# A change to a kernel

A Trainium2 kernel in Tile. Each change is traced through the code before it is run; then its result is given, and at the end why.

## The inputs

From the reference program:

~~~python
D_MODEL = 1024
BATCH = 1
SEQ = 1024
DEPTH = 1
PLE_DIM = 256
ATT_HEADS = 8
ATT_KV_HEADS = 2
HEAD_DIM = 64
ATT_WIDTH = ATT_HEADS * HEAD_DIM
KV_WIDTH = ATT_KV_HEADS * HEAD_DIM
WINDOW = 128
BLOCK_Q = 128
ROPE_THETA = 10000.0
RWKV_HEADS = 8
RWKV_HEAD = 64
RWKV_WIDTH = RWKV_HEADS * RWKV_HEAD
DECAY_LORA = 64
AAA_LORA = 64
GATE_LORA = 128
RWKV_GN_EPS = 64e-5
ATT_COLS = ATT_WIDTH + 2 * KV_WIDTH
SHIFT_COLS = 3 * RWKV_WIDTH + DECAY_LORA + AAA_LORA + GATE_LORA
GATE_COLS = 2 * D_MODEL
IN_WIDTH = ATT_COLS + SHIFT_COLS + GATE_COLS
N_GROUPS = 4
EXPERTS_PER_GROUP = 8
N_EXPERTS = N_GROUPS * EXPERTS_PER_GROUP
TOP_K = 2
D_EXPERT = 512
MOE_BLOCK = 256
NORM_EPS = 1e-6
NEG_INF = -1e30
kernel_name = "hybrid_swa_rwkv7_hiermoe_block"
~~~

The reference program's inputs, by name, type and shape:

~~~text
x: float32 [1, 1024, 1024]
p: float32 [1, 1, 1024, 256]
positions: int32 [1, 1024]
ln_mix: float32 [1, 1024]
w_in: float32 [1, 1024, 4608]
mu_shift: float32 [1, 1792]
w0: float32 [1, 512]
w_decay_up: float32 [1, 64, 512]
a0: float32 [1, 512]
w_aaa_up: float32 [1, 64, 512]
w_gate_up: float32 [1, 128, 512]
k_k: float32 [1, 512]
k_a: float32 [1, 512]
r_k: float32 [1, 512]
ln_x_w: float32 [1, 512]
ln_x_b: float32 [1, 512]
sinks: float32 [1, 8]
w_branch_att: float32 [1, 512, 1024]
w_branch_rwkv: float32 [1, 512, 1024]
w_out: float32 [1, 1024, 1024]
ln_moe: float32 [1, 1024]
w_group: float32 [1, 1024, 4]
b_group: float32 [1, 4]
w_expert: float32 [1, 1024, 32]
b_expert: float32 [1, 32]
w_gate_e: float32 [1, 32, 1024, 512]
w_up_e: float32 [1, 32, 1024, 512]
w_down_e: float32 [1, 32, 512, 1024]
ln_ple: float32 [1, 1024]
w_ple_gate: float32 [1, 1024, 1024]
w_ple_proj: float32 [1, 256, 1024]
ln_final: float32 [1024]
~~~

## The kernel

This version passes the check below. Parts that the changes do not touch are left out, as marked.

~~~python
import math
from contextlib import ExitStack
from itertools import chain
import concourse.bass as bass
import concourse.tile as tile
from concourse import mybir
from concourse._compat import with_exitstack
F32 = mybir.dt.float32
F32R = mybir.dt.float32r
I32 = mybir.dt.int32
U32 = mybir.dt.uint32
AF = mybir.ActivationFunctionType
ALU = mybir.AluOpType
AX = mybir.AxisListType
PSUM = bass.MemoryType.PSUM
DRAM = bass.MemoryType.DRAM
S = 1024
D = 1024
NT = 8
NE = 32
CAP = 96
NRAW1, EPLE = 37, 10
NOV = 22
F_FR, F_PR, F_CH, F_INV = 2, 1, 2, 2
DE = 512
VEC = {}
_o = 0
for _n, _c in (("ln_mix", 8), ("mu", 14), ("a0", 4), ("k_k", 4), ("k_a", 4), ("r_k", 4),
               ("ln_x_w", 4), ("ln_x_b", 4), ("ln_ple", 8), ("ln_moe", 8)):
    VEC[_n] = slice(_o, _o + _c)
    _o += _c
NV = _o
CA = {}
_o = 0
for _n, _c in (("ident", 128), ("msk", 128), ("offm", 64), ("offt", 64), ("dm", 64), ("ind2", 2), ("i16", 256), ("tri", 128),
               ("bones", 128), ("band", 256), ("invf", 32)):
    CA[_n] = slice(_o, _o + _c)
    _o += _c
NCA = _o
CB = {}
_o = 0
for _n, _c in (("ident", 128), ("stri", 128), ("ones", 128), ("iota", 128), ("tok", 8),
               ("desc4", 4), ("desc8", 8), ("ecap", 10), ("jrow", NOV)):
    CB[_n] = slice(_o, _o + _c)
    _o += _c
NCB = _o
def _splits(c, bits, n):
    out = []
    for _ in range(n):
        m, e = math.frexp(c)
        q = math.floor(m * (1 << bits))
        p = math.ldexp(q, e - bits)
        out.append(p)
        c -= p
    return out
class Kern:
    def __init__(self, tc, a):
        self.tc, self.nc, self.a = tc, tc.nc, a
    def mm(self, out, l, r, start=True, stop=True, skip=False):
        return self.nc.tensor.matmul(out, l, r, start=start, stop=stop, skip_group_check=skip)
    def tr(self, out, in_):
        k = in_.shape[0]
        return self.nc.tensor.transpose(out, in_, self.ident[:k, :k])
    def ptile(self, tag="w", bufs=None):
        return self.ps.tile([128, 512], F32, name="ps_" + tag, tag="py" if tag == "mm2" else tag, bufs=bufs or self.psb[tag])
    def blk(self, z, name, dt=F32):
        pool, n = self.big[z]
        return pool.tile([128, 4096], dt, name=name, tag="b" + z, bufs=n)
    def split_into(self, hi, lo, raw):
        self.nc.scalar.activation(hi, raw, AF.Copy)
        self.nc.vector.tensor_sub(lo, raw, hi.bitcast(F32))
    def split(self, raw, n, tag, bufs=2, shape=None):
        nc = self.nc
        shp = list(raw.shape)
        wh = self.wp.tile(shp, F32R, name=tag + "h", tag=tag + "h", bufs=bufs)
        wl = self.wp.tile(shp, F32R, name=tag + "l", tag=tag + "l", bufs=bufs)
        nc.scalar.activation(wh, raw, AF.Copy)
        nc.vector.tensor_sub(wl, raw, wh.bitcast(F32))
        return wh, wl
    def stage_a_load(self, xp):
        self.xs = []
        for t in range(8):
            x = xp.tile([128, D], F32, name="x", bufs=8)
            self.nc.sync.dma_start(x, self.a["x"][t * 128:(t + 1) * 128, :])
            self.xs.append(x)
    def stage_a(self, xp, hh, hl, hf):
        nc = self.nc
        xs = self.xs[hf * 4:hf * 4 + 4]
        for x in xs:
            r = self.rms_rstd(xp, x, "rs")
            nc.vector.tensor_scalar(x, x, r, None, op0=ALU.mult)
        sl = slice(hf * 512, hf * 512 + 512)
        for k in range(8):
            p = self.ptile(("w", "c", "py")[k % 3])
            for i in range(4):
                self.tr(p[:, i * 128:(i + 1) * 128], xs[i][:, k * 128:(k + 1) * 128])
            g = self.vec[:, VEC["ln_mix"]][:, k:k + 1]
            nc.scalar.activation(hh[k][:, sl], p, AF.Copy, scale=g)
            nc.vector.scalar_tensor_tensor(hl[k][:, sl], p, g, hh[k][:, sl].bitcast(F32),
                                           op0=ALU.mult, op1=ALU.subtract)
    def gemm_steps(self, p, wh, wl, hh, hl, hf, nk):
        sl = slice(hf * 512, hf * 512 + 512)
        for k in range(nk):
            self.mm(p, wh[:, k, :], hh[k][:, sl], start=(k == 0), stop=False)
            self.mm(p, wh[:, k, :], hl[k][:, sl], start=False, stop=False)
            self.mm(p, wl[:, k, :], hh[k][:, sl], start=False, stop=(k == nk - 1))
            yield
    def chunk_gemm(self, wh, wl, hh, hl, hf, nk=8, tag="mm"):
        p = self.ptile(tag)
        for _ in self.gemm_steps(p, wh, wl, hh, hl, hf, nk):
            pass
        return p
    def w_cols(self, w, c0, n=128, nk=8):
        raw = self.wp.tile([128, 8, 128], F32, name="raw", tag="raw", bufs=2)
        v = raw[:, :nk, :n]
        self.nc.sync.dma_start(v, w.rearrange("(k p) n -> p k n", p=128)[:, :, c0:c0 + n])
        return v
    def w_chunks(self, w, c0, c1, nk=8):
        for c in range(c0 // 128, c1 // 128):
            wh, wl = self.split(self.w_cols(w, c * 128, nk=nk), 128, "w")
            yield c, wh, wl
    def stage_b_rwkv(self, hh, hl):
        nc = self.nc
        for c, wh, wl in self.w_chunks(self.a["w_in"], 768, 2560):
            rc = c - 6
            mu = self.vec[:, VEC["mu"]][:, rc:rc + 1]
            om = self.omu[:, rc:rc + 1]
            for hf in range(2):
                p = self.chunk_gemm(wh, wl, hh, hl, hf)
                t1 = self.ep.tile([128, 512], F32, name="t1", tag="ep", bufs=3)
                nc.scalar.activation(t1, p, AF.Copy, scale=om)
                zs = t1
                if hf == 0:
                    nc.vector.tensor_copy(self.zlast[:, rc:rc + 1], p[:, 511:512])
                else:
                    nc.vector.scalar_tensor_tensor(zs[:, 0:1], self.zlast[:, rc:rc + 1], mu, t1[:, 0:1],
                                                   op0=ALU.mult, op1=ALU.add)
                nc.vector.scalar_tensor_tensor(zs[:, 1:512], p[:, 0:511], mu, t1[:, 1:512],
                                               op0=ALU.mult, op1=ALU.add)
                nc.sync.dma_start(self.zT[rc, :, hf * 512:hf * 512 + 512], zs)
    def qkv_out(self, c, hf, p):
        t1 = self.ep.tile([128, 512], F32, name="t1", tag="ep", bufs=3)
        self.nc.scalar.activation(t1, p, AF.Copy)
        self.nc.sync.dma_start(self.qkvd[c, :, hf * 512:hf * 512 + 512], t1)
    def stage_b_qkv(self, hh, hl, c0):
        for c, wh, wl in self.w_chunks(self.a["w_in"], c0 * 128, 768):
            for hf in range(2):
                self.qkv_out(c, hf, self.chunk_gemm(wh, wl, hh, hl, hf))
    def stage_b_gates(self, hh, hl):
        nc = self.nc
        get = lambda c: self.split(self.w_cols(self.a["w_in"], c * 128), 128, "w")
        nxt = get(20)
        for c in range(20, 36):
            wh, wl = nxt
            if c + 1 < 36:
                nxt = get(c + 1)
            for hf in range(2):
                p = self.ptile("mm")
                yield from self.gemm_steps(p, wh, wl, hh, hl, hf, 8)
                t1 = self.ep.tile([128, 512], F32, name="t1", tag="ep", bufs=3)
                nc.scalar.activation(t1, p, AF.Tanh, scale=0.5)
                nc.vector.tensor_scalar(t1, t1, 0.5, 0.5, op0=ALU.mult, op1=ALU.add)
                nc.sync.dma_start(self.gT[c - 20, :, hf * 512:hf * 512 + 512], t1)
    def fill(self, n):
        for _ in range(n):
            next(self.filler, None)
    def rope_tables(self, pool):
        nc = self.nc
        MAGIC = 12582912.0
        n = 256
        pi = pool.tile([128, 8], I32, name="pos_i")
        nc.sync.dma_start(pi, self.a["positions"].rearrange("(t p) -> p t", p=128))
        pf = pool.tile([128, 8], F32, name="pos_f")
        nc.vector.tensor_copy(pf, pi)
        r = pool.tile([128, 8, 32], F32, name="rp_r")
        k = pool.tile([128, 8, 32], F32, name="rp_k")
        kh = pool.tile([128, 8, 32], F32, name="rp_kh")
        invf = self.ca[:, CA["invf"]]
        nc.vector.tensor_tensor(r, pf[:, :, None].to_broadcast([128, 8, 32]),
                                invf[:, None, :].to_broadcast([128, 8, 32]), op=ALU.mult)
        two_pi = 2 * math.pi
        nc.vector.tensor_scalar(k, r, 1.0 / two_pi, MAGIC, op0=ALU.mult, op1=ALU.add)
# ... lines 183 to 197 left out
    def att_block(self, n, ap):
# ... lines 199 to 202 left out
        def rope(p, nh, dst_add):
            v = p.rearrange("p (h s f) -> p h s f", h=nh, s=2)
            ra = ap.tile([128, 8, 2, 32], F32, name="ra", bufs=1)[:, :nh]
            rb = ap.tile([128, 8, 2, 32], F32, name="rb", bufs=1)[:, :nh]
            nc.vector.tensor_tensor(ra, v, cos[:, None, None, :].to_broadcast([128, nh, 2, 32]), op=ALU.mult)
            for s in range(2):
                nc.vector.tensor_tensor(rb[:, :, s, :], v[:, :, 1 - s, :],
                                        cs[:, n, 1 + s, None, :].to_broadcast([128, nh, 32]), op=ALU.mult)
            dst_add(ra, rb)
        qkv = ap.tile([128, 6, 128], F32, name="qkv", bufs=2)
# ... lines 213 to 216 left out
        qr = ap.tile([128, 512], F32, name="qr", bufs=1)
# ... lines 218 to 222 left out
        kr = ap.tile([128, 2, 2, 64], F32, name="kr", bufs=1)
        def kadd(ra, rb):
            f = lambda t: t.rearrange("p h s f -> p h (s f)")[:, :, None, :].to_broadcast([128, 2, 2, 64])
            nc.vector.tensor_add(kr, f(ra), f(rb))
        rope(pk[:, 0:128], 2, kadd)
        V = ap.tile([128, 128], F32, name="V", bufs=3)
# ... lines 229 to 232 left out
        qT = ap.tile([128, 4, 128], F32, name="qT", bufs=2)
# ... lines 234 to 237 left out
        kT = ap.tile([128, 2, 128], F32, name="kT", bufs=3)
# ... lines 239 to 242 left out
        sm = ap.tile([128, 4, 2, 256], F32, name="sm", bufs=1)
        mx = ap.tile([128, 8], F32, name="mx", bufs=2)
        band = self.ca[:, CA["band"]][:, 256 - nk:]
        for jj in range(2):
            for par in range(2):
# ... lines 248 to 250 left out
                for j2 in range(2):
                    j = jj * 2 + j2
                    for hi, b in enumerate(halves):
                        self.mm(pv[:, j2, hi * 128:(hi + 1) * 128], qT[rows, j, :], self.kvs[n - 1 + b][0][rows, jj, :])
                dst = sm[:, jj * 2:jj * 2 + 2, par, :nk]
                nc.vector.scalar_tensor_tensor(dst, pv, 0.125, band[:, None, :].to_broadcast([128, 2, nk]),
# ... lines 257 to 259 left out
        nm = ap.tile([128, 8], F32, name="nm", bufs=2)
        nc.vector.tensor_max(nm, mx, self.sinks)
        se = ap.tile([128, 8], F32, name="se", bufs=2)
# ... lines 263 to 265 left out
        den = ap.tile([128, 8], F32, name="den", bufs=2)
# ... lines 267 to 271 left out
        py = self.ptile("py")
# ... lines 273 to 275 left out
        for j in range(4):
            pp = self.ptile("w")
            for par in range(2):
                for hi in range(len(halves)):
                    self.tr(pp[:, par * nk + hi * 128:par * nk + hi * 128 + 128],
                            sm[:, j, par, hi * 128:(hi + 1) * 128])
            PT = ap.tile([128, 512], F32, name="PT", bufs=2)
            if j % 2:
# ... lines 284 to 287 left out
            for par in range(2):
                for hi, b in enumerate(halves):
                    self.mm(py[par * 64:par * 64 + 64, j * 128:(j + 1) * 128],
                            self.kvs[n - 1 + b][1][:, g * 64:(g + 1) * 64],
                            PT[:, par * nk + hi * 128:par * nk + hi * 128 + 128],
                            start=(hi == 0), stop=(hi == len(halves) - 1))
        yT = ap.tile([128, 4, 128], F32, name="yT", bufs=1)
        nc.scalar.activation(yT.rearrange("p a b -> p (a b)"), py, AF.Copy)
        nc.sync.dma_start(self.yaT.rearrange("c p t -> p c t")[:, :, tok], yT)
    def rwkv_front(self, b, rp):
# ... lines 298 to 300 left out
        zr = rp.tile([128, 14, 128], F32, name="zr", bufs=1)
        nc.sync.dma_start(zr, self.zT.rearrange("c p t -> p c t")[:, :, tok])
        vs = rp.tile([128, 4, 2, 64], F32, name="vs", bufs=1)
# ... lines 304 to 308 left out
        f = lambda n: rp.tile([128, 4, 128], F32, name=n, tag="f", bufs=5)
        flat = lambda t: t.rearrange("p a b -> p (a b)")
        bc = lambda n: self.vec[:, VEC[n]][:, :, None].to_broadcast([128, 4, 128])
        xw = rp.tile([128, 128], F32, name="xw", bufs=1)
# ... lines 313 to 328 left out
        ex = rp.tile([128, 4, 2, 65], F32, name="ex", bufs=1)
        ei = rp.tile([128, 4, 2, 64], F32, name="ei", bufs=1)
# ... lines 331 to 334 left out
        el = rp.tile([128, 4, 2, 1], F32, name="el", bufs=3)
# ... lines 336 to 341 left out
        nn = rp.tile([128, 8], F32, name="nn", bufs=2)
# ... lines 343 to 365 left out
        bk = rp.tile([128, 4, 2, 2, 64], F32, name="bk", bufs=1)
        stk = rp.tile([128, 4, 2, 2, 128], F32, name="stk", bufs=2)
# ... lines 368 to 381 left out
        bonus = rp.tile([128, 4, 128], F32, name="bonus", bufs=2)
        nc.vector.tensor_tensor(bonus, p.rearrange("p (a b) -> p a b", a=4), v, op=ALU.mult)
        st["bonus"] = bonus
        xg = rp.tile([128, 128], F32, name="xg", bufs=2)
# ... lines 386 to 389 left out
    def rwkv_pairs(self, b, st, rp):
        nc = self.nc
        bk, stk = st["bk"], st["stk"]
        ab = rp.tile([128, 2, 4, 128], F32, name="ab", bufs=2)
# ... lines 394 to 410 left out
        x = rp.tile([128, 2, 4, 64], F32, name="xd", tag="f", bufs=5)
        nc.vector.tensor_tensor(x, ab[:, :, :, 0:64], self.ca[:, CA["dm"]][:, None, None, :].to_broadcast([128, 2, 4, 64]),
                                op=ALU.mult)
        xc = rp.tile([128, 8, 16], F32, name="xc", bufs=1)
        nc.vector.tensor_reduce(xc, x.rearrange("p c j (q t) -> p (c j) t q", q=4), op=ALU.add, axis=AX.X)
        nc.sync.dma_start(dA.rearrange("cj p t -> p cj t"), xc)
        sa = rp.tile([64, 16, 16], F32, name="sa", bufs=1)
        nc.sync.dma_start(sa, dA.rearrange("cj (q s) t -> (cj q) s t", q=8))
        T = rp.tile([64, 2, 16, 16], F32, name="T16", bufs=1)
        tmp = rp.tile([64, 128], F32, name="sub", bufs=1)
# ... lines 421 to 430 left out
        dc = rp.tile([128, 16, 16], F32, name="dc", bufs=1)
        nc.sync.dma_start(dc, dT.rearrange("z cj p t -> p (z cj) t"))
        st["dc"] = dc
    def rwkv_tokmajor(self, b, st, rp):
# ... lines 435 to 437 left out
        for c in range(2):
# ... lines 439 to 441 left out
            t = rp.tile([128, 4, 128], F32, name="bkt", bufs=3)
# ... lines 443 to 445 left out
        svu = [rp.tile([128, 4, 2, 64], F32, name="svu", bufs=4) for _ in range(2)]
# ... lines 447 to 454 left out
    def rwkv_inverse(self, b, st, rp):
# ... lines 456 to 461 left out
        n = lambda name: rp.tile(shp, F32, name=name, tag="td", bufs=4)
# ... lines 463 to 474 left out
        for i in range(3):
# ... lines 476 to 479 left out
            x = n("x") if i < 2 else rp.tile(shp, F32, name="tt", bufs=2)
# ... lines 481 to 483 left out
    def rwkv_chunk(self, b, c, st, nxt, rp):
# ... lines 485 to 487 left out
            st["py"] = [self.ptile("py") for _ in range(2)]
# ... lines 489 to 503 left out
        zs = rp.tile([128, 4, 64], F32, name="zs", bufs=2)
# ... lines 505 to 512 left out
        if not last:
# ... lines 514 to 519 left out
            fc = rp.tile([128, 4, 1], F32, name="fc", bufs=2)
            nc.gpsimd.tensor_tensor(fc, el[:, :, c], eln, op=ALU.mult)
            tmp = rp.tile([128, 4, 64], F32, name="tmp", bufs=2)
# ... lines 523 to 530 left out
    def rwkv_out(self, b, st, rp):
        nc = self.nc
        fy = [p[:, :256].rearrange("p (a v) -> p a v", a=4) for p in st["py"]]
        g = lambda n: rp.tile([128, 4, 128], F32, name=n, tag="g", bufs=2)
        st8 = rp.tile([128, 8], F32, name="st8", bufs=2)
# ... lines 536 to 544 left out
        vr = rp.tile([128, 8], F32, name="vr", bufs=2)
# ... lines 546 to 578 left out
    def rwkv_first(self, sts, rp):
        st = sts[0] = self.rwkv_front(0, rp)
        self.rwkv_pairs(0, st, rp)
        self.rwkv_tokmajor(0, st, rp)
        self.rwkv_inverse(0, st, rp)
    def mixer_consts(self, cp):
        nc, a = self.nc, self.a
        self.ca = cp.tile([128, NCA], F32, name="ca")
        self.ident = cp.tile([128, 128], F32, name="ident")
        nc.sync.dma_start(self.ident, a["ca"][:, CA["ident"]])
        self.omu = cp.tile([128, 14], F32, name="omu")
        self.zlast = cp.tile([128, 14], F32, name="zlast")
        self.ha0 = cp.tile([128, 4], F32, name="ha0")
        self.nka = cp.tile([128, 4], F32, name="nka")
        self.omka = cp.tile([128, 4], F32, name="omka")
        self.wdw0 = cp.tile([128, 512], F32, name="wdw0")
        self.wa = cp.tile([128, 512], F32, name="wa")
        self.wg = cp.tile([128, 512], F32, name="wg")
        self.rkb = cp.tile([128, 4, 128], F32, name="rkb")
        self.sinks = cp.tile([128, 8], F32, name="sinks")
        self.sm = cp.tile([128, 4, 64], F32, name="s_master")
        self.one = cp.tile([128, 1], F32, name="one")
        nc.vector.memset(self.one, 1.0)
        self.mhalf = cp.tile([128, 1], F32, name="mhalf")
# ... lines 603 to 618 left out
    def common(self, ctx):
        nc, tc = self.nc, self.tc
        gp = ctx.enter_context(tc.tile_pool(name="glob", bufs=1))
        self.gp = gp
        self.vec = gp.tile([128, NV], F32, name="vec")
        nc.sync.dma_start(self.vec, self.a["vec"])
        self.eps6 = gp.tile([128, 1], F32, name="eps6")
        nc.vector.memset(self.eps6, 1e-6)
        self.epsg = gp.tile([128, 1], F32, name="epsg")
        nc.vector.memset(self.epsg, 64e-5)
        dp = ctx.enter_context(tc.tile_pool(name="dram", bufs=1, space=DRAM))
        self.zT = dp.tile([14, 128, S], F32, name="zT")
        self.qkvd = dp.tile([6, 128, S], F32, name="qkvd")
        self.dA = [dp.tile([8, 128, 16], F32, name=f"dA{i}") for i in range(2)]
        self.dT = [dp.tile([2, 8, 128, 16], F32, name=f"dT{i}") for i in range(2)]
        self.gT = dp.tile([16, 128, S], F32, name="gT")
        self.yaT = dp.tile([4, 128, S], F32, name="yaT")
        self.yrT = dp.tile([4, 128, S], F32, name="yrT")
        self.mA = dp.tile([8, 128, S], F32, name="mA")
        self.x2d = dp.tile([S, D], F32, name="x2d")
        self.h2d = dp.tile([S, D], F32, name="h2d")
        self.yb = dp.tile([2 * S, D], F32, name="yb")
        self.ovt = dp.tile([NOV * CAP, 4], F32, name="ovt")
        self.ps = ctx.enter_context(tc.tile_pool(name="ps", bufs=1, space=PSUM))
        self.psb = {"mm": 2, "w": 2, "c": 2, "py": 2, "mm2": 2}
    def mixer(self):
        tc, nc = self.tc, self.nc
        R = dict(side="right")
        self.c_w = ExitStack()
        self.wp = self.c_w.enter_context(tc.tile_pool(name="wp", bufs=1, **R))
        self.ep = self.c_w.enter_context(tc.tile_pool(name="ep", bufs=1, **R))
        c_m = ExitStack()
        self.mixer_consts(c_m.enter_context(tc.tile_pool(name="mc", bufs=1, **R)))
        ks = lambda t: [t[k // 4][:, (k % 4) * S:(k % 4 + 1) * S] for k in range(8)]
        hh = ks([self.blk("0", f"hh{i}", F32R) for i in range(2)])
        hl = ks([self.blk("0", f"hl{i}", F32R) for i in range(2)])
        with tc.tile_pool(name="xp", bufs=1) as xp:
            self.stage_a_load(xp)
# ... lines 657 to 662 left out
        with tc.tile_pool(name="qk", bufs=1) as ap:
            self.stage_b_qkv(hh, hl, 2)
            self.cos_sin = ap.tile([128, 8, 3, 32], F32, name="cos_sin")
# ... lines 666 to 670 left out
        with tc.tile_pool(name="rp", bufs=1) as rp:
# ... lines 672 to 680 left out
    def lazy(f):
        yield from f()
    def load_y(self, z, src, name):
        hi, lo = self.blk(z, name + "h", F32R), self.blk(z, name + "l", F32R)
        for c in range(4):
            for h in range(2):
                sl = slice(c * S + h * 512, c * S + h * 512 + 512)
                t = self.ep.tile([128, 512], F32, name="ysp", tag="ep", bufs=3)
                self.nc.sync.dma_start(t, src[c, :, h * 512:h * 512 + 512])
                self.split_into(hi[:, sl], lo[:, sl], t)
        return tuple([t[:, c * S:c * S + S] for c in range(4)] for t in (hi, lo))
    def branch(self, name, y, br, emit, tags):
        nc = self.nc
        n = 0
        for c2 in range(4):
            raw = self.wp.tile([128, 4, 256], F32, name="raw", tag="raw", bufs=2)
            nc.sync.dma_start(raw, self.a[name].rearrange("(k p) n -> p k n", p=128)[:, :, c2 * 256:c2 * 256 + 256])
            wh, wl = self.split(raw, 256, "w")
            for i in range(2):
                c = 2 * c2 + i
                cs = slice(i * 128, i * 128 + 128)
                for h in range(2):
                    g = self.ep.tile([128, 512], F32, name="g", tag="ep", bufs=3)
                    nc.sync.dma_start(g, self.gT[br * 8 + c, :, h * 512:h * 512 + 512])
                    p = self.ptile(tags[n % len(tags)])
                    n += 1
                    yield from self.gemm_steps(p, wh[:, :, cs], wl[:, :, cs], *y, h, 4)
                    emit(c, h, g, p)
    def branch_a(self):
        y = self.load_y("0", self.yaT, "ya")
        def emit(c, h, g, p):
            self.nc.vector.tensor_tensor(g, g, p, op=ALU.mult)
            self.nc.sync.dma_start(self.mA[c, :, h * 512:h * 512 + 512], g)
        yield from self.branch("w_branch_att", y, 0, emit, ("mm",))
    def branch_b(self):
        y = self.load_y("1", self.yrT, "yb")
        self.mhi = [self.blk("12"[h], f"mhi{h}", F32R) for h in range(2)]
        self.mlo = [self.blk("0", f"mlo{h}", F32R) for h in range(2)]
        nc = self.nc
        def emit(c, h, g, p):
            sl = slice(c * 512, c * 512 + 512)
            ma = self.ep.tile([128, 512], F32, name="ma", tag="ep", bufs=3)
            nc.sync.dma_start(ma, self.mA[c, :, h * 512:h * 512 + 512])
            nc.vector.tensor_tensor(g, g, p, op=ALU.mult)
            nc.vector.tensor_add(g, g, ma)
            self.split_into(self.mhi[h][:, sl], self.mlo[h][:, sl], g)
        for _ in self.branch("w_branch_rwkv", y, 1, emit, ("mm", "c")):
            pass
    def load_wo(self):
        his, los = [], []
        v = self.a["w_out"].rearrange("(k p) n -> p k n", p=128)
        for q, z in enumerate("02"):
            lo, hi = self.blk(z, f"wol{q}", F32R), self.blk(z, f"woh{q}", F32R)
            for k in range(4):
                sl = slice(k * D, k * D + D)
                raw = self.wp.tile([128, D], F32, name="raw", tag="raw", bufs=2)
                self.nc.sync.dma_start(raw, v[:, 4 * q + k, :])
                self.split_into(hi[:, sl], lo[:, sl], raw)
                los.append(lo[:, sl])
                his.append(hi[:, sl])
        return his, los
    def rms_rstd(self, pool, x, tag, junk=None):
        nc = self.nc
        jk = junk if junk is not None else pool.tile([128, D], F32, name="jk", tag="jk", bufs=1)
        m = pool.tile([128, 1], F32, name=tag + "m", tag=tag + "m", bufs=4)
        nc.scalar.activation(jk, x, AF.Square, accum_out=m)
        nc.vector.tensor_scalar(m, m, 1.0 / D, 1e-6, op0=ALU.mult, op1=ALU.add)
        return self.rsqrt(pool, m, tag)
    def rsqrt(self, pool, m, tag, bufs=2):
        nc = self.nc
        shp = list(m.shape)
        r = pool.tile(shp, F32, name=tag + "r", tag=tag + "r", bufs=bufs)
        s = pool.tile(shp, F32, name=tag + "s", tag=tag + "s", bufs=bufs)
# ... lines 754 to 756 left out
        for _ in range(3):
# ... lines 758 to 761 left out
    def w_out(self, pool, w, rt):
# ... lines 763 to 766 left out
        for i in range(NT):
            tok = slice(i * 128, i * 128 + 128)
            x = pool.tile([128, D], F32, name="x2", bufs=3)
            nc.sync.dma_start(x, a["x"][tok, :])
            mh, ml = self.mhi[i // 4], self.mlo[i // 4]
            sq = pool.tile([128, 2], F32, name="x2q", bufs=3)
            for n in range(2):
# ... lines 774 to 781 left out
                jk = pool.tile([128, 512], F32, name="jk", bufs=2)
# ... lines 783 to 788 left out
                    prev = i, x, self.route_norm(pool, i, x, sq), self.ptile("py")
        for q in range(2):
            self.route_logits(pool, rt, *prev, q)
    def route_consts(self, pool):
        nc, a = self.nc, self.a
        self.cb = pool.tile([128, NCB], F32, name="cb")
        nc.scalar.dma_start(self.cb, a["cb"])
        self.lnm = pool.tile([128, D], F32, name="lnm")
        nc.scalar.dma_start(self.lnm, a["ln_moe"][None, :].to_broadcast([128, D]))
        self.wr = pool.tile([128, 8, 36], F32, name="wr")
# ... lines 799 to 802 left out
        self.br = pool.tile([128, 36], F32, name="br")
        nc.scalar.dma_start(self.br[:, 0:4], a["b_group"][None, :].to_broadcast([128, 4]))
        nc.scalar.dma_start(self.br[:, 4:36], a["b_expert"][None, :].to_broadcast([128, 32]))
        self.M = pool.tile([128, NT, 2, 32], F32, name="M")
        self.pk = pool.tile([128, NT, 2], F32, name="pk")
        self.C = pool.tile([128, NT + 1, 32], F32, name="C")
        nc.vector.memset(self.C[:, 0], 0.0)
        self.val = pool.tile([128, NT, 2, 4], F32, name="val")
# ... lines 811 to 815 left out
        self.slots = self.ptile("py")
    def route_norm(self, pool, i, x, sq):
        nc, V = self.nc, self.nc.vector
        m = pool.tile([128, 1], F32, name="rmm", bufs=2)
        V.tensor_add(m, sq[:, 0:1], sq[:, 1:2])
        V.tensor_scalar(m, m, 1.0 / D, 1e-6, op0=ALU.mult, op1=ALU.add)
        r = self.rsqrt(pool, m, "rm")
        h = pool.tile([128, D], F32, name="h2", bufs=2)
        V.scalar_tensor_tensor(h, x, r, self.lnm, op0=ALU.mult, op1=ALU.mult)
        nc.sync.dma_start(self.h2d[i * 128:i * 128 + 128, :], h)
        return r
    def route_logits(self, pool, rt, i, x, r, pl, q):
        nc = self.nc
        p = self.ptile()
        for k in range(4):
            self.tr(p[:, k * 128:(k + 1) * 128], x[:, (4 * q + k) * 128:(4 * q + k + 1) * 128])
        hT = pool.tile([128, 4, 128], F32, name="h2T", bufs=2)
        nc.scalar.activation(hT.rearrange("p a b -> p (a b)"), p, AF.Copy)
        for k in range(4):
            self.mm(pl[:, 0:36], hT[:, k, :], self.wr[:, 4 * q + k, :], start=(q == 0 and k == 0), stop=(q == 1 and k == 3))
        if q == 1:
            self.route_tile(rt, i, r, pl)
    def route_tile(self, rt, i, r, pl):
        nc, V, cb = self.nc, self.nc.vector, self.cb
        cnt = [0]
        def t(*shape):
            cnt[0] += 1
            return rt.tile([128] + list(shape), F32, name=f"ro{cnt[0]}", bufs=2)
        L = t(36)
        V.scalar_tensor_tensor(L, pl[:, 0:36], r, self.br, op0=ALU.mult, op1=ALU.add)
        def first_max(oh, src, n):
            mx, v, vm = t(1), t(n), t(1)
            V.tensor_reduce(mx, src, op=ALU.max, axis=AX.X)
            V.scalar_tensor_tensor(v, src, mx, cb[:, CB[f"desc{n}"]], op0=ALU.is_equal, op1=ALU.mult)
            V.tensor_reduce(vm, v, op=ALU.max, axis=AX.X)
            V.tensor_scalar(oh, v, vm, None, op0=ALU.is_equal)
            return mx
        G, EL = L[:, 0:4], L[:, 4:36].rearrange("p (g e) -> p g e", g=4)
# ... lines 854 to 864 left out
        M = self.M[:, i]
# ... lines 866 to 887 left out
        for k in range(2):
            so = rt.tile([128, CAP], F32, name="so", bufs=3)
# ... lines 890 to 892 left out
    def route(self, pool, keep):
        nc, V, cb = self.nc, self.nc.vector, self.cb
        cnt = [0]
        def t(*shape):
            cnt[0] += 1
            return pool.tile([128] + list(shape), F32, name=f"rf{cnt[0]}")
        BIG = 1e6
        tt, tmp = t(96)[:CAP], t(64)[:CAP]
        V.tensor_copy(tt, self.slots[:CAP, :96])
        idx = keep.tile([128, 64], I32, name="idx")[:CAP]
# ... lines 903 to 905 left out
        self.sw = keep.tile([128, 32], F32, name="sw")[:CAP]
# ... lines 907 to 930 left out
        self.ej = keep.tile([128, NOV], I32, name="ej")
        V.tensor_scalar(ej, ej, 31.0, None, op0=ALU.min)
        V.tensor_copy(self.ej, ej)
        self.nover = keep.tile([128, 1], I32, name="nover")
        V.tensor_copy(self.nover, cur[:, 31:32])
        f = lambda v: v.rearrange("p t k e -> p (t k) e") if len(v.shape) == 4 else v.rearrange("p t k -> p (t k)")
        mp, og, under = t(2 * NT, 32), t(2 * NT), t(2 * NT)
        V.tensor_tensor(mp, f(self.M), ost[:, None, :].to_broadcast([128, 2 * NT, 32]), op=ALU.mult)
        V.tensor_reduce(og, mp, op=ALU.add, axis=AX.X)
        V.scalar_tensor_tensor(og, og, float(CAP), f(self.pk), op0=ALU.mult, op1=ALU.add)
        V.tensor_scalar(under, f(self.pk), float(CAP), BIG, op0=ALU.is_lt, op1=ALU.mult)
        self.ovi = keep.tile([128, 2 * NT], I32, name="ovi")
        V.scalar_tensor_tensor(self.ovi, og, -float(CAP), under, op0=ALU.add, op1=ALU.add)
        self.ovr = keep.tile([128, 2 * NT, 4], F32, name="ovr")
        V.tensor_copy(self.ovr, f(self.val))
    def xt(self, mo, n):
        return mo.tile([128, 1024], F32R, name=n, tag=n, bufs=2)
    def gather(self, xg, gidx):
        self.nc.gpsimd.indirect_dma_start(out=xg, out_offset=None, in_=self.h2d[:, :],
                                          in_offset=bass.IndirectOffsetOnAxis(ap=gidx, axis=0),
                                          bounds_check=S - 1, oob_is_err=False)
    def expert_rows(self, mo, xg):
        nc = self.nc
        xh = self.xt(mo, "xh")[:, :8 * CAP].rearrange("p (k t) -> p k t", k=8)
        xl = self.xt(mo, "xl")[:, :8 * CAP].rearrange("p (k t) -> p k t", k=8)
        for q in range(2):
            p = self.ptile("c")
            for k in range(4):
                c = (4 * q + k) * 128
                self.tr(p[:, k * CAP:(k + 1) * CAP], xg[:, c:c + 128])
            f = lambda t: t[:, 4 * q:4 * q + 4, :].rearrange("p a b -> p (a b)")
            p = p[:, :4 * CAP]
            nc.scalar.activation(f(xh), p, AF.Copy)
            nc.vector.tensor_sub(f(xl), p, f(xh).bitcast(F32))
        return xh, xl
    def expert_raw(self, w):
        n = w.shape[1]
        raw = self.blk("1110000"[self.nraw % 7] if self.nraw < NRAW1 else "0", "mraw").rearrange("p (k n) -> p k n", n=n)
        self.nraw += 1
        v = w.rearrange("(k p) n -> p k n", p=128)
        h = v.shape[1] // 2
        for q in range(2):
            self.nc.sync.dma_start(raw[:, q * h:q * h + h, :], v[:, q * h:q * h + h, :])
        return [raw]
    def pieces(self, mo, raw, n):
        nc = self.nc
        st = 1024 // n
        src = (r[:, k0:k0 + st, :] for r in raw for k0 in range(0, r.shape[1], st))
        for k0, r in enumerate(src):
            wh = mo.tile([128, st, n], F32R, name="wh", tag="mwh", bufs=4)
            wl = mo.tile([128, st, n], F32R, name="wl", tag="mwl", bufs=4)
            nc.scalar.activation(wh, r, AF.Copy)
            nc.vector.tensor_sub(wl, r, wh.bitcast(F32))
            for i in range(st):
                yield k0 * st + i, wh[:, i, :], wl[:, i, :]
    def expert_in(self, mo, x, w):
        xh, xl = x
        p = self.ptile("mm")[:CAP]
        for k, wh, wl in self.pieces(mo, w, DE):
            self.mm(p, xh[:, k, :], wh, start=(k == 0), stop=False)
            self.mm(p, xh[:, k, :], wl, start=False, stop=False)
            self.mm(p, xl[:, k, :], wh, start=False, stop=(k == 7))
        return p
    def expert_gate(self, mo, x, w):
        p = self.expert_in(mo, x, w)
        sg = mo.tile([CAP, DE], F32, name="sg", bufs=2)
        self.nc.scalar.activation(sg, p, AF.Silu)
        return sg
    def expert_up(self, mo, x, w, sg):
        p = self.expert_in(mo, x, w)
        self.nc.vector.tensor_tensor(sg, sg, p, op=ALU.mult)
    def expert_down(self, mo, sg, w, sidx, sw):
        nc = self.nc
        p = self.ptile("w")
        for k in range(4):
            self.tr(p[:, k * CAP:(k + 1) * CAP], sg[:, k * 128:(k + 1) * 128])
        p = p[:, :4 * CAP]
        hh = mo.tile([128, 4, CAP], F32R, name="hh", bufs=2)
        hl = mo.tile([128, 4, CAP], F32R, name="hl", bufs=2)
        fl = lambda t: t.rearrange("p a b -> p (a b)")
        nc.scalar.activation(fl(hh), p, AF.Copy)
        nc.vector.tensor_sub(fl(hl), p, fl(hh).bitcast(F32))
        pd = [self.ptile("py")[:CAP] for _ in range(2)]
        for k, wh, wl in self.pieces(mo, w, D):
            for n in range(2):
                sl = slice(n * 512, n * 512 + 512)
                self.mm(pd[n], hh[:, k, :], wh[:, sl], start=(k == 0), stop=False)
                self.mm(pd[n], hh[:, k, :], wl[:, sl], start=False, stop=False)
                self.mm(pd[n], hl[:, k, :], wh[:, sl], start=False, stop=(k == 3))
        y = mo.tile([128, D], F32, name="y", tag="y", bufs=3)[:CAP]
        nc.scalar.activation(y[:, 0:512], pd[0], AF.Copy, scale=sw)
        nc.vector.tensor_scalar(y[:, 512:1024], pd[1], sw, None, op0=ALU.mult)
        nc.gpsimd.indirect_dma_start(out=self.yb[:, :], out_offset=bass.IndirectOffsetOnAxis(ap=sidx, axis=0),
                                     in_=y, in_offset=None, bounds_check=2 * S - 1, oob_is_err=False)
    def overflow(self, mo, xg):
        nc, tc, a = self.nc, self.tc, self.a
        with tc.tile_pool(name="ov", bufs=1) as ov:
            init = mo.tile([CAP, NOV, 4], F32, name="ovinit", tag="y", bufs=3)
            nc.vector.memset(init, 1e6)
            nc.sync.dma_start(self.ovt.rearrange("(j p) q -> p j q", p=CAP), init)
            for i in range(2 * NT):
                nc.gpsimd.indirect_dma_start(
                    out=self.ovt[:, :], out_offset=bass.IndirectOffsetOnAxis(ap=self.ovi[:, i:i + 1], axis=0),
                    in_=self.ovr[:, i, :], in_offset=None, bounds_check=NOV * CAP - 1, oob_is_err=False)
            with tc.For_i(0, self.nov) as j:
                tab = ov.tile([CAP, 4], F32, name="ovtab")
                nc.sync.dma_start(tab, self.ovt[bass.ds(j * CAP, CAP), :])
                ti = ov.tile([CAP, 4], I32, name="ovti")
                nc.vector.tensor_scalar(ti, tab, -1.0, None, op0=ALU.add)
                ev = nc.sync.value_load(self.ej[0:1, bass.ds(j, 1)], min_val=0, max_val=NE - 1)
                def raw(n):
                    w = a[n][bass.ds(ev, 1)].rearrange("a k n -> (a k) n")
                    v = w.rearrange("(k p) n -> p k n", p=128)
                    st = 1024 // v.shape[2]
                    for k in range(0, v.shape[1], st):
                        t = mo.tile([128, 1024], F32, name="ovraw", tag="pgr", bufs=2).rearrange("p (k n) -> p k n", k=st)
                        nc.sync.dma_start(t, v[:, k:k + st, :])
                        yield t
                self.gather(xg, ti[:, 1:2])
                x = self.expert_rows(mo, xg)
                sg = self.expert_gate(mo, x, raw("w_gate_e"))
                self.expert_up(mo, x, raw("w_up_e"), sg)
                self.expert_down(mo, sg, raw("w_down_e"), ti[:, 0:1], tab[:, 2:3])
    def moe(self, mo, keep):
        nc, tc, a = self.nc, self.tc, self.a
        wg, wu, wd = (a[n] for n in ("w_gate_e", "w_up_e", "w_down_e"))
        order = [wg[0]]
        for e in range(NE):
            order += [wu[e]] + ([wg[e + 1]] if e + 1 < NE else []) + [wd[e]]
        raws = [self.expert_raw(w) for w in order[:7]]
        def raw():
            if self.nraw < len(order):
                raws.append(self.expert_raw(order[self.nraw]))
            return raws.pop(0)
        self.xgs = [mo.tile([128, D], F32, name=f"xg{i}") for i in range(3)]
        xgs = [t[:CAP] for t in self.xgs]
        for t in xgs:
            nc.gpsimd.memset(t, 0.0)
        self.nov = nc.values_load(self.nover[0:1, 0:1], min_val=0, max_val=NOV - 1)
        with tc.If(self.nov > 0):
            self.overflow(mo, xgs[0])
        def gath(e):
            if e < NE:
                self.gather(xgs[e % 3], self.gidx[:, e:e + 1])
        for e in range(3):
            gath(e)
        x = self.expert_rows(mo, xgs[0])
        gath(3)
        sg = self.expert_gate(mo, x, raw())
        for e in range(NE):
            self.expert_up(mo, x, raw(), sg)
            if e == EPLE:
                ple = self.ple_in()
            if e >= EPLE:
                next(ple, None)
            if e + 1 < NE:
                x = self.expert_rows(mo, xgs[(e + 1) % 3])
                gath(e + 4)
                nsg = self.expert_gate(mo, x, raw())
            self.expert_down(mo, sg, raw(), self.sidx[:, e:e + 1], self.sw[:, e:e + 1])
            sg = nsg
    def ple_in(self):
        nc, a = self.nc, self.a
        wb, pb = self.blk("1", "wpp", F32R), self.blk("1", "pT", F32R)
        hi, lo, th, tl = (t[:, i * 2048:i * 2048 + 2048] for t in (wb, pb) for i in range(2))
        raw = self.blk("1", "ppr")
        wr, pr = raw[:, 0:2048].rearrange("p (k n) -> p k n", k=2), raw[:, 2048:4096].rearrange("p (t n) -> p t n", t=8)
        nc.sync.dma_start(wr, a["w_ple_proj"].rearrange("(k p) n -> p k n", p=128))
        nc.sync.dma_start(pr, a["p"].rearrange("(t p) n -> p t n", p=128))
        yield
        for k in range(2):
            sl = slice(k * D, k * D + D)
            self.split_into(hi[:, sl], lo[:, sl], wr[:, k, :])
        yield
        for hf in range(2):
            for k in range(2):
                p = self.ptile("c")
                for i in range(4):
                    self.tr(p[:, i * 128:(i + 1) * 128], pr[:, 4 * hf + i, k * 128:(k + 1) * 128])
                sl = slice(k * S + hf * 512, k * S + hf * 512 + 512)
                nc.scalar.activation(th[:, sl], p, AF.Copy)
                nc.vector.tensor_sub(tl[:, sl], p, th[:, sl].bitcast(F32))
            yield
        self.ple = th, tl, hi, lo
        ob = self.blk("1", "ppo")
        self.pps = [ob[:, i * D:i * D + D] for i in range(4)]
        for i in range(4):
            for n in range(2):
                self.ple_proj(i, n)
                yield
    def ple_proj(self, i, n):
        th, tl, wh, wl = self.ple
        p = self.ptile("c")
        for k in range(2):
            t = slice(k * S + i * 128, k * S + i * 128 + 128)
            w = slice(k * D + n * 512, k * D + n * 512 + 512)
            self.mm(p, th[:, t], wh[:, w], start=(k == 0), stop=False)
            self.mm(p, th[:, t], wl[:, w], start=False, stop=False)
            self.mm(p, tl[:, t], wh[:, w], start=False, stop=(k == 1))
        self.nc.scalar.activation(self.pps[i][:, n * 512:n * 512 + 512], p, AF.Copy, scale=0.5)
    def tail_front(self, pool, mo, i):
        nc = self.nc
        tok = slice(i * 128, i * 128 + 128)
        x = self.xgs[i % 3]
        th, tl = self.xt(mo, "xh"), self.xt(mo, "xl")
        m = pool.tile([128, 2], F32, name="rpm2", bufs=2)
        for q in range(2):
            sl = slice(q * 512, q * 512 + 512)
            y = mo.tile([128, 2, 512], F32, name="yin", tag="mwl", bufs=4)
            nc.sync.dma_start(y, self.yb.rearrange("(t k) d -> t k d", k=2)[tok, :, sl])
            nc.vector.tensor_add(x[:, sl], x[:, sl], y[:, 0])
            nc.vector.tensor_add(x[:, sl], x[:, sl], y[:, 1])
            p = self.ptile("w")
            for k in range(4):
                c = (4 * q + k) * 128
                self.tr(p[:, k * 128:(k + 1) * 128], x[:, c:c + 128])
            nc.scalar.activation(th[:, sl], p, AF.Copy)
            nc.vector.tensor_sub(tl[:, sl], p, th[:, sl].bitcast(F32))
            nc.scalar.activation(y[:, 0], x[:, sl], AF.Square, accum_out=m[:, q:q + 1])
        ms = pool.tile([128, 1], F32, name="rpm", bufs=2)
        nc.vector.tensor_add(ms, m[:, 0:1], m[:, 1:2])
        nc.vector.tensor_scalar(ms, ms, 4.0 / D, 4e-6, op0=ALU.mult, op1=ALU.add)
        return x, th, tl, self.rsqrt(pool, ms, "rp")
    def tail_back(self, pool, mo, i, w, lnf, xt, pp, out):
        nc = self.nc
        tok = slice(i * 128, i * 128 + 128)
        x, th, tl, r = xt
        wh, wl = w
        m = pool.tile([128, 2], F32, name="rfm2", bufs=2)
        for n, tag in enumerate(("mm", "py")):
            sl = slice(n * 512, n * 512 + 512)
            p = self.ptile(tag)
            for k in range(8):
                ks = slice(k * 128, k * 128 + 128)
                self.mm(p, th[:, ks], wh[k][:, sl], start=(k == 0), stop=False)
                self.mm(p, th[:, ks], wl[k][:, sl], start=False, stop=False)
                self.mm(p, tl[:, ks], wh[k][:, sl], start=False, stop=(k == 7))
            sg = mo.tile([128, 512], F32, name="psg", tag="sg", bufs=2)
            nc.scalar.activation(sg, p, AF.Tanh, scale=r)
            nc.vector.scalar_tensor_tensor(sg, sg, 1.0, pp[:, sl], op0=ALU.add, op1=ALU.mult)
            nc.vector.tensor_add(x[:, sl], x[:, sl], sg)
            nc.scalar.activation(sg, x[:, sl], AF.Square, accum_out=m[:, n:n + 1])
        ms = pool.tile([128, 1], F32, name="rfm", bufs=2)
        nc.vector.tensor_add(ms, m[:, 0:1], m[:, 1:2])
        nc.vector.tensor_scalar(ms, ms, 1.0 / D, 1e-6, op0=ALU.mult, op1=ALU.add)
        r = self.rsqrt(pool, ms, "rf")
        for n in range(2):
            sl = slice(n * 512, n * 512 + 512)
            nc.vector.scalar_tensor_tensor(x[:, sl], x[:, sl], r, lnf[:, sl], op0=ALU.mult, op1=ALU.mult)
        nc.sync.dma_start(out[tok, :], x)
    def load_pg(self, mo):
        nc = self.nc
        v = self.a["w_ple_gate"].rearrange("(k p) n -> p k n", p=128)
        self.pg = ([], [])
        raws = []
        for k in range(10):
            if k < 8:
                raws.append(mo.tile([128, D], F32, name="pgr", bufs=2))
                nc.sync.dma_start(raws[k], v[:, k, :])
            if k < 2:
                continue
            k -= 2
            if k % 4 == 0:
                hi, lo = self.blk("0", f"pgh{k}", F32R), self.blk("0", f"pgl{k}", F32R)
            sl = slice(k % 4 * D, k % 4 * D + D)
            g = self.vec[:, VEC["ln_ple"]][:, k:k + 1]
            nc.scalar.activation(hi[:, sl], raws[k], AF.Copy, scale=g)
            nc.vector.scalar_tensor_tensor(lo[:, sl], raws[k], g, hi[:, sl].bitcast(F32),
                                           op0=ALU.mult, op1=ALU.subtract)
            self.pg[0].append(hi[:, sl])
            self.pg[1].append(lo[:, sl])
            yield
    def tail(self, pool, mo, out):
        nc, a = self.nc, self.a
        self.load_x3(0)
        pg = self.load_pg(mo)
        for i in range(4, NT):
            self.pps.append(mo.tile([128, D], F32, name="ppo", tag="mwh", bufs=4))
            for n in range(2):
                self.ple_proj(i, n)
                next(pg)
        lnf = mo.tile([128, D], F32, name="lnf", tag="y", bufs=3)
        fr = {0: self.tail_front(pool, mo, 0)}
        nc.sync.dma_start(lnf, a["ln_final"][None, :].to_broadcast([128, D]))
        for i in range(NT):
            if i + 1 < NT:
                self.load_x3(i + 1)
                fr[i + 1] = self.tail_front(pool, mo, i + 1)
            self.tail_back(pool, mo, i, self.pg, lnf, fr.pop(i), self.pps[i], out)
    def load_x3(self, i):
        self.nc.sync.dma_start(self.xgs[i % 3], self.x2d[i * 128:i * 128 + 128, :])
    def run(self, out):
        tc = self.tc
        with ExitStack() as ctx:
            self.common(ctx)
            self.big = {"0": (ctx.enter_context(tc.tile_pool(name="big0", bufs=1, side="right")), 4)}
            self.mixer()
            self.post_mixer(out)
    def post_mixer(self, out):
        tc, nc = self.tc, self.nc
        self.nraw = 0
        with ExitStack() as ctx:
            keep = ctx.enter_context(tc.tile_pool(name="keep", bufs=1))
            self.big["1"] = (ctx.enter_context(tc.tile_pool(name="big1", bufs=1)), 3)
            with tc.tile_pool(name="rt", bufs=1) as rt:
                self.route_consts(rt)
                self.ident = keep.tile([128, 128], F32, name="identk")
                nc.vector.tensor_copy(self.ident, self.cb[:, CB["ident"]])
                with tc.tile_pool(name="big2", bufs=1) as b2:
                    self.big["2"] = (b2, 3)
                    self.branch_b()
                    w = self.load_wo()
                    self.c_w.close()
                    with tc.tile_pool(name="op", bufs=1, side="right") as op:
                        self.w_out(op, w, rt)
                with tc.tile_pool(name="ro", bufs=1) as ro:
                    self.route(ro, keep)
            mo = ctx.enter_context(tc.tile_pool(name="mo", bufs=1, side="right"))
            self.moe(mo, keep)
            with tc.tile_pool(name="tail", bufs=1) as tp:
                self.tail(tp, mo, out)
def host_consts():
    import numpy as np
    p = np.arange(128)
    ca = np.zeros((128, NCA), np.float32)
    ca[:, CA["ident"]] = np.eye(128)
    t = np.arange(64)
    pp = p % 64
    ca[:, CA["msk"]] = np.concatenate([pp[:, None] < t[None], pp[:, None] <= t[None]], 1)
    q = pp[:, None] // 16
    u = t[None] // 16
# ... lines 1262 to 1266 left out
    same = (p[:, None] // 64) == (p[None] // 64)
# ... lines 1268 to 1303 left out
INS = ["x", "p", "positions", "vec", "ca", "cb", "w_in", "w0", "w_decay_up", "w_aaa_up", "w_gate_up", "sinks",
       "w_branch_att", "w_branch_rwkv", "w_out", "ln_moe", "w_group", "b_group", "w_expert", "b_expert",
       "w_gate_e", "w_up_e", "w_down_e", "w_ple_gate", "w_ple_proj", "ln_final"]
def hybrid_layer_kernel(tc, a, out):
    Kern(tc, a).run(out)
def kernel(**inputs):
# ... lines 1310 to 1315 left out
    aps = {n: nc.dram_tensor(f"in_{n}_dram", h[n].shape, mybir.dt.from_np(h[n].dtype), kind="ExternalInput").ap()
           for n in INS}
    out = nc.dram_tensor("out_0_dram", (1, S, D), F32, kind="ExternalOutput").ap()
# ... lines 1319 to 1323 left out
~~~

## The check

Each version is built for the chip and then run in the instruction-level simulator with its race detector on. The run must end, and the outputs must be finite and agree with the reference within bounds. A version can fail by a data race, a semaphore race, a deadlock, NaN or inf, wrong values, a read of memory that it has not written, or a refusal by the build. The simulator fills memory that was never written with NaN and refuses most reads of bytes that still belong to an earlier tile. Tile gives a tile its slot at its first write; tiles of one tag take their slots in the order in which the code first writes them, while other ready work may be reordered; a deadlock over slots is found when the kernel is built.

## Change 1, to the kernel above

~~~diff
--- before.py
+++ after.py
@@ -19,7 +19,7 @@
 NT = 8
 NE = 32
 CAP = 96
-NRAW1, EPLE = 37, 10
+NRAW1, EPLE = 37, 8
 NOV = 22
 F_FR, F_PR, F_CH, F_INV = 2, 1, 2, 2
 DE = 512
@@ -1091,13 +1091,14 @@
             sg = nsg
     def ple_in(self):
         nc, a = self.nc, self.a
-        wb, pb = self.blk("1", "wpp", F32R), self.blk("1", "pT", F32R)
-        hi, lo, th, tl = (t[:, i * 2048:i * 2048 + 2048] for t in (wb, pb) for i in range(2))
         raw = self.blk("1", "ppr")
         wr, pr = raw[:, 0:2048].rearrange("p (k n) -> p k n", k=2), raw[:, 2048:4096].rearrange("p (t n) -> p t n", t=8)
         nc.sync.dma_start(wr, a["w_ple_proj"].rearrange("(k p) n -> p k n", p=128))
         nc.sync.dma_start(pr, a["p"].rearrange("(t p) n -> p t n", p=128))
         yield
+        yield
+        wb, pb = self.blk("1", "wpp", F32R), self.blk("1", "pT", F32R)
+        hi, lo, th, tl = (t[:, i * 2048:i * 2048 + 2048] for t in (wb, pb) for i in range(2))
         for k in range(2):
             sl = slice(k * D, k * D + D)
             self.split_into(hi[:, sl], lo[:, sl], wr[:, k, :])
~~~

### Trace

1. The hunks, in order.
   - Hunk 1: `EPLE` goes from 10 to 8, so `ple_in()` is created and first advanced at e=8.
   - Hunk 2, removal: the `wpp`/`pT` tile() calls (pool `big1`, tag `b1`, 3 slots) leave the top of `ple_in`.
   - Hunk 2, addition: a second bare `yield`, then the same two calls and the `hi, lo, th, tl` slices. No shape changes.

2. Names and operands. `hi, lo, th, tl` are bound before `split_into` and before `th[:, sl]` is written. `wr` and `pr` are written by the two DMAs before any read. Shapes and engines are as before. A tile takes its slot at its first write, so moving the tile() calls alone changes nothing: `ppr` was already written first.

3. Raw numbering. Seven raws are preloaded. The pre-loop `raw()` allocates 7 and pops 0. In the trips traced here, up pops 3e+1, gate(e+1) pops 3e+2 and down(e) pops 3e+3; each call allocates the index 7 above the one it pops. `"1110000"[nraw % 7]` below 37 puts 28, 29, 30, 35 and 36 in `b1`; 31 to 34 and everything from 37 on go to `b0`.
   - Trip 0: pops 1, 2, 3 and allocates 8, 9, 10.
   - Trip 8: pops 25, 26, 27 and allocates 32, 33, 34.
   - Trip 9: pops 28, 29, 30 and allocates 35, 36, 37.
   - Trip 11: pops 34 (up 11), 35 (gate 12), 36 (down 11).

4. Generator timing after the change.
   - e=8: the `ppr` loads.
   - e=9: the empty step.
   - e=10: `split_into` writes `wpp`.
   - e=11: hf=0, two `c` banks, `pT` written.

   Before the change these were e=10 for the loads, e=11 for the split and e=12 for hf=0.

5. First-write order in `b1` is now 28, 29, 30, `ppr`, 35, 36, `wpp`, `pT`. Does `ppr` block anything by coming early? It waits for 28, read by up 9; 35 waits for 29 (gate 10) and 36 for 30 (down 9). None of those readers needs `ppr`, so this part drains.

6. `wpp` at e=10: the slots hold `ppr`, 35 and 36. `ppr` stays live, since `pr` is read by the transposes of both halves. `wpp` therefore needs 35 released, and 35 is read by gate 12 in trip 11, later in the code. Other ready work may move ahead. The `pieces` of gate 12 read 35 in four pieces (`st = 1024 // 512` = 2, 8 k rows) into `mwh`/`mwl`, 4 slots each, freed by the matmuls of up 11. Those need neither `wpp` nor `xh` of expert 12. `wpp` gets its slot.

7. `pT` at e=11: its slot can only be that of 36, because `ppr` is still live and `wpp` has taken the slot of 35. What must happen before 36 is released? `expert_down(11)` must copy all four of its pieces into `mwh`/`mwl`. Those tiles come after gate 12's four in the same tags, and gate 12's four fill all four slots. Down 11's first piece waits for gate 12's matmuls.

8. Gate 12's matmuls read `xh`/`xl` from `self.expert_rows(mo, xgs[(e + 1) % 3])`, called in trip 11 after `next(ple, None)`. That function takes `self.ptile("c")`, and `psb["c"]` is 2. Just before it, the hf=0 step took both `c` banks, for k=0 and k=1. Each is released only after `nc.scalar.activation(th[:, sl], p, AF.Copy)` and the subtraction into `tl`, and both write `pT`.

9. Closing the chain: `pT` waits for 36; 36 waits for `mwh`/`mwl` slots; those wait for gate 12's matmuls; they wait for `xh` of expert 12; that waits for a `c` bank; both banks wait for `pT`. Could reordering break it? Same-tag first writes keep code order, so expert 12's `c` tile cannot pass the ple tiles, and down 11's pieces cannot pass gate 12's. Every link is a slot or a data dependence.

10. The old timing as a comparison: hf=0 fell at e=12, after `expert_rows(12)`, gate 12 and down 11 in the code, so 36 could be released without those `c` banks. The earlier start removes exactly that separation.

11. Remaining places: `ppo` comes after `pT` and needs a slot from `ppr`, reached only past the cycle. Sums and values are otherwise untouched. The left-out parts of `w_out` and `route` come before this loop in the code and do not enter this cycle.

12. Weighing: no race or stale read appears, since every first write waits for a release. The cycle in step 9 holds on every schedule that keeps tag order, and should surface as a slot deadlock while the kernel is built.

Verdict before the run: it deadlocks (chance of passing: 4 in 100).

### Result

The version deadlocked.

~~~text
DeadlockException: Deadlock detected!
Tile pgr_15327 (needed by I-15328, InstDMACopy from kernel.py::1190) is waiting for a slot of tag 'pgr' (without tag= or offset=, a tile's tag is its name) of pool 'mo' (bufs=2); all of that tag's slots are held by pgr_15323, pgr_15325.
Tile ps_c_11803 (needed by I-11804, InstMatmult from kernel.py::63) is waiting for a slot of tag 'c' of pool 'ps' (bufs=2); all of that tag's slots are held by ps_c_11787, ps_c_11794.
Tile wh_11880 (needed by I-11882, InstActivation from kernel.py::982) is waiting for a slot of tag 'mwh' of pool 'mo' (bufs=4); all of that tag's slots are held by wh_11824, wh_11834, wh_11844, wh_11854.
Tile pT_11612 (needed by I-11792, InstActivation from kernel.py::1112) is waiting for a slot of tag 'b1' of pool 'big1' (bufs=3); all of that tag's slots are held by mraw_11460, ppr_11268, wpp_11611.
Tile mraw_11742 (needed by I-11743, InstDMACopy from kernel.py::973) is waiting for a slot of tag 'b0' of pool 'big0' (bufs=4); all of that tag's slots are held by mraw_11506, mraw_11566, mraw_11636, mraw_11682.
If the tiles on a line above must be live at the same time, raise bufs= for their tag or give some of them another tag.
  line 1320, in kernel: with tile.TileContext(nc) as tc:
~~~

## Trying a fix

Step 9 found it: `pT_11612` waits on `mraw_11460` (raw 36), `wh_11880` on gate 12's four `mwh` tiles, and `ps_c_11803` on `ps_c_11787` and `ps_c_11794`. A `yield` before the `hf` loop moves both banks past `expert_rows(12)`.

~~~diff
--- before.py
+++ after.py
@@ -1104,4 +1104,5 @@
             self.split_into(hi[:, sl], lo[:, sl], wr[:, k, :])
         yield
+        yield
         for hf in range(2):
             for k in range(2):
~~~

The loads stay at e=8 and the split at e=10; hf=0 moves to e=12, after gate 12 and down 11, so raw 36 can be released before `pT` needs its slot. `wpp` still waits for the later gate 12, whose chain uses neither `wpp` nor a ple bank. `ppo` falls at e=14, after the last read of `ppr` at e=13. The steps still end well before e=31, and no space is added. The main risk is an unseen slot dependence. Chance of passing: 93 in 100.

The patched version passed the check.

The run confirms that the cycle is gone and that no second fault shows in the check; the patched version was not run on a chip. The patch cures the fault for the check. It gives up the earlier hf=0 step, which is back at e=12 as before the change, while the loads at e=8 and the split at e=10 stay early. Moving `next(ple, None)` below `expert_rows` in `moe` is another place, untested.

## Why change 1 failed

The rule comes from the check's statement: tiles of one tag are first written in code order, so expert 12's `c` tile cannot overtake the ple tiles of hf=0. A ple step that takes both `c` banks must therefore stand after every use of that tag on which the release of its destination's slot depends.

Before the change this held because hf=0 fell at e=12, after `expert_rows` and gate for 12 and down for 11 in the code. The added `yield` restores that order, so this is a cure and not a silenced check.

On a chip. The build stops while the instructions are being ordered, so no program exists and nothing reaches a chip.

The trace in hindsight. The forecasts were right: the trace predicted the deadlock, and the try predicted the pass. Steps 7 to 9 decided it, and step 10's comparison with the earlier timing also holds: the patched version puts hf=0 back at e=12 and passes. The failing run bears out step 6, since `wpp_11611` is listed as a holder and so did get a slot. The trace did not predict the `b0` and `pgr` lines, likely backlog behind the cycle; they are gone with it. Neither the trace of the cycle nor the patch rested on left-out lines.

To carry over. When a generator that shares a slot pool and a PSUM tag with the main loop is advanced earlier, list which tile must free each slot it takes, and check that the freeing reader does not depend on a tile that comes later in code in a tag whose slots the generator has filled with tiles that can be released only after the waiting tile is written.
